# A change to a kernel

A Trainium2 kernel in raw Bass. Each change is traced through the code before it is run; then its result is given, and at the end why.

## The inputs

From the reference program:

~~~python
D_MODEL = 1024
BATCH = 1
SEQ = 256
DEPTH = 4
N_MIXERS = 3
N_GDN = (DEPTH + 2) // 3
N_SB = (DEPTH + 1) // 3
N_DSA = DEPTH // 3
D_FF = 2816
NORM_EPS = 1e-6
ROPE_THETA = 500000.0
Q_BLOCK = 128
GDN_HEADS = 8
GDN_HEAD_DIM = 128
GDN_DIM = GDN_HEADS * GDN_HEAD_DIM
GDN_CONV = 4
GDN_CHUNK = 64
GDN_IN = 4 * GDN_DIM + 2 * GDN_HEADS
SB_HEADS = 8
SB_HEAD_DIM = 128
SB_DIM = SB_HEADS * SB_HEAD_DIM
DSA_HEADS = 8
DSA_Q_RANK = 384
DSA_KV_RANK = 256
DSA_ROPE_DIM = 32
DSA_NOPE_DIM = 96
DSA_QK_DIM = DSA_ROPE_DIM + DSA_NOPE_DIM
DSA_V_DIM = 128
DSA_IDX_HEADS = 8
DSA_IDX_DIM = 64
DSA_TOPK_MAX = 256
DSA_IN = DSA_Q_RANK + DSA_KV_RANK + DSA_ROPE_DIM + DSA_IDX_DIM + DSA_IDX_HEADS
DEPTH_2 = 2
GLA_HEADS = 4
GLA_DK = 128
GLA_DV = 128
GLA_QK = GLA_HEADS * GLA_DK
GLA_V = GLA_HEADS * GLA_DV
GLA_GATE_RANK = 16
GLA_GATE_NORM = 16.0
GLA_CHUNK = 64
GMLP_GROUPS = 4
GMLP_GROUP_CH = 128
GMLP_WIDTH = GMLP_GROUPS * GMLP_GROUP_CH
GMLP_CHUNK = 128
MOBA_HEADS = 4
MOBA_HD = 128
def setup_inputs(seed=0):
    out = dict(first_inputs(seed))
    for name, value in second_inputs(seed + 1).items():
        if name != "x":
            out[name + "_2"] = value
    return out
def setup_inputs(seed=0):
    import zlib
    import numpy as np
    out = dict(_drawn_inputs(seed))
    spreads = {}
    factors = {'dsa_cq_norm': 3.186,
     'dsa_ckv_norm': 8.0,
     'dsa_kidx_norm': 3.281,
     'b_gate_2': 7.629,
     'gla_norm_w_2': 26.928,
     'gmlp_ln_g_2': 52.31,
     'gmlp_ln_b_2': 50.008,
     'gmlp_b_s_2': 2.996}
    for name, (base, spread) in spreads.items():
        noise = np.random.default_rng([zlib.crc32(name.encode()), seed]).standard_normal(out[name].shape)
        drawn = base * np.exp(spread * noise) if base else spread * noise
        out[name] = jnp.asarray(drawn.astype(out[name].dtype))
    for name, factor in factors.items():
        out[name] = (out[name] * factor).astype(out[name].dtype)
    return out
~~~

## The kernel

This version passes the check below. Parts that the changes do not touch are left out, as marked.

~~~python
from contextlib import ExitStack
import numpy as np
import concourse.bass as bass
from concourse import mybir
ALU = mybir.AluOpType
ACT = mybir.ActivationFunctionType
F32 = mybir.dt.float32
F32R = mybir.dt.float32r
I32 = mybir.dt.int32
AX = mybir.AxisListType.X
P = 128
D = 1024
S = 256
# ... lines 14 to 67 left out
class Queue:
    def __init__(self, name, sem):
        self.name, self.sem, self.ops, self.n, self.seen = name, sem, [], 0, {}
    def wait(self, *tokens):
        need = {}
        def add(t):
            if isinstance(t, list):
                for u in t:
                    add(u)
            elif t is not None and t[1]:
                need[t[0]] = max(need.get(t[0], 0), t[1])
        add(list(tokens))
# ... lines 80 to 108 left out
class Prog:
    def __init__(self, nc, ctx, ten):
# ... lines 111 to 129 left out
        self.xh = self.tensor("xh", [P, 8, S], F32R, at); at += 8192
        self.xl = self.tensor("xl", [P, 8, S], F32R, at); at += 8192
# ... lines 132 to 141 left out
    def restart(self):
# ... lines 143 to 158 left out
        self.lt = [None] * 8
# ... lines 160 to 191 left out
    def late_lt(self):
        return LateTokens(self.lt)
# ... lines 194 to 236 left out
    def _split_piece(self, p):
# ... lines 238 to 243 left out
        a = self.act(lambda e: e.activation(h, r, ACT.Copy), self.land[p], prev)
        b = self.dve(lambda e: e.tensor_tensor(l, r, h.bitcast(F32), ALU.subtract), self.land[p], a)
# ... lines 246 to 273 left out
    def bank(self):
# ... lines 275 to 279 left out
        self.held.add(i)
# ... lines 281 to 312 left out
                            o = o.rearrange("p (a b) -> p a b", a=2)
                        a, c = h_[:, k + j, xs], l_[:, k + j, xs]
                        first, final = k + j == 0, k + j == KT - 1
                        pe.wait(fr if first else None, wt, ltok[k + j] if isinstance(ltok, tuple) else ltok)
                        pe(lambda e, o=o, a=a, r=r1, f=first: e.matmul(o, a, r, start=f, stop=False), inc=False)
                        pe(lambda e, o=o, a=a, r=r2: e.matmul(o, a, r, start=False, stop=False), inc=False)
                        last[t][s] = pe(lambda e, o=o, a=c, r=r1, z=final: e.matmul(o, a, r, start=False, stop=z),
                                        inc=(final or (j == m - 1 and t == 1 and s == half - 1)))
                if (j % 2 or half == 2) and j < m - 1:
                    self.poll()
            self.done(pe.last())
            k += m
            self.poll()
        for t in range(2):
            for s in range(half):
                b, ps, _ = banks[t][s]
                evac(t, s, ps[:, 0:w], last[t][s], b)
    def projB(self, lhs, ltok, W, c0, nt, evac, KT=8):
        pe = self.pe
        h_, l_ = lhs
        i = 0
        late = None
        while i < nt:
            m = min(2, nt - i)
            assert KT * m * P <= PIECE
            v = W[0:KT * P, c0 + i * P:c0 + (i + m) * P].rearrange("(a p) n -> p a n", p=P)
            wh, wl, wt = self.use((KT, m * P), [(None, v)])
            b, ps, fr = self.bank()
            pe.wait(fr, wt)
            for k0 in range(0, KT, 4):
                for q in range(m):
                    o = ps[:, q * S:(q + 1) * S]
                    for k in range(k0, min(KT, k0 + 4)):
                        pe.wait(ltok[k] if isinstance(ltok, tuple) else ltok)
                        a1, a2 = wh[:, k, q * P:(q + 1) * P], wl[:, k, q * P:(q + 1) * P]
                        x1, x2 = h_[:, k, :], l_[:, k, :]
                        f, z = k == 0 and q == 0, k == KT - 1
                        pe(lambda e, o=o, a=a1, r=x1, f=f: e.matmul(o, a, r, start=f, stop=False, skip_group_check=True), inc=False)
                        pe(lambda e, o=o, a=a1, r=x2: e.matmul(o, a, r, start=False, stop=False, skip_group_check=True), inc=False)
                        tk = pe(lambda e, o=o, a=a2, r=x1, z=z: e.matmul(o, a, r, start=False, stop=z, skip_group_check=True), inc=z)
                if k0 + 4 >= KT:
                    self.done(pe.last())
                self.poll()
            if late is not None:
                late()
            late = lambda i=i, m=m, ps=ps, tk=tk, b=b: evac(i, m, ps[:, 0:m * S], tk, b)
            i += m
        late()
    def ac(self, out, in_, func, *tok, scale=1.0, bias=0.0, acc=None):
        return self.act(lambda e: e.activation(out, in_, func, scale=scale, bias=bias, accum_out=acc) if acc is not None
                        else e.activation(out, in_, func, scale=scale, bias=bias), *tok)
    def tt(self, out, a, b, op, *tok, q=None):
        return (q or self.dve)(lambda e: e.tensor_tensor(out, a, b, op), *tok)
    def ts(self, out, a, s1, s2, o0, o1, *tok, q=None):
        if o1 is None:
            return (q or self.dve)(lambda e: e.tensor_scalar(out, a, s1, None, o0), *tok)
        return (q or self.dve)(lambda e: e.tensor_scalar(out, a, s1, s2, o0, o1), *tok)
    def stt(self, out, a, s, b, o0, o1, *tok):
        return self.dve(lambda e: e.scalar_tensor_tensor(out, a, s, b, o0, o1), *tok)
    def cp(self, out, in_, *tok, q=None):
        if q is self.act:
            return self.ac(out, in_, ACT.Copy, *tok)
        return (q or self.dve)(lambda e: e.tensor_copy(out, in_), *tok)
    def mm(self, out, a, b, *tok, start=True, stop=True, inc=True):
        return self.pe(lambda e: e.matmul(out, a, b, start=start, stop=stop), *tok, inc=inc)
    def tr(self, out, a, *tok, inc=True):
        i = self.C(C_ID)
        return self.pe(lambda e: e.transpose(out, a, i), *tok, inc=inc)
    def xT(self, s, src, tok, g, bias=None):
        for k in (4 * s, 4 * s + 2):
            b, ps, fr = self.bank()
            self.pe.wait(fr, tok)
            for j in range(2):
                for t in range(2):
                    tk = self.tr(ps[:, j * S + t * P:j * S + (t + 1) * P], src[:, t, (k + j) * P:(k + j + 1) * P],
                                 inc=(j == 1 and t == 1))
            if bias is None:
                aa = [self.ac(self.xh[:, k + j, :], ps[:, j * S:(j + 1) * S], ACT.Copy, tk, scale=g(k + j)) for j in range(2)]
                for j in range(2):
                    z = self.stt(self.xl[:, k + j, :], ps[:, j * S:(j + 1) * S], g(k + j),
# ... lines 393 to 403 stand in the diff
        for t in range(2):
            self.sq = self.ac(self.junk[:, :], self.x[:, t, 512 * s:512 * s + 512], ACT.Square, self.xt[t, s],
                              self.act.last(), acc=self.st[:, 2 * s + t:2 * s + t + 1])
    def stats_end(self):
        st = self.st
        z = self.tt(st[:, 4:6], st[:, 0:2], st[:, 2:4], ALU.add, self.sq)
        self.act(lambda e: e.preload_act_table_set(SETX), inc=False)
        a = self.ac(st[:, 6:8], st[:, 4:6], ACT.Ln, z, scale=1.0 / D, bias=self.const[:, C_EPS:C_EPS + 1])
        self.rt = self.ac(st[:, 16:18], st[:, 6:8], ACT.Exp, a, self.dve.last(), scale=-0.5)
    def normed(self, s, gcol):
        self.xT(s, self.x, [self.xt[0, s], self.xt[1, s]], lambda k: self.vec[:, gcol + k:gcol + k + 1])
        self.stats(s)
        if s == 1:
            self.stats_end()
        yield
    def rows_r(self):
        d = self.junk[:, 0:256]
        z = None
        for t in range(2):
            z = self.ts(d[:, t * P:(t + 1) * P], self.C(C_ID), self.st[:, 16 + t:17 + t], None, ALU.mult, None, self.rt, self.sq)
        b, ps, fr = self.bank()
        tk = self.mm(ps[:, 0:256], self.C(C_ONE), d, fr, z)
        a = self.cp(self.rbc[:, :], ps[:, 0:256], tk, self.dve.last(), q=self.act)
        self.free(b, a)
        return a
    def tail(self, lhs, ltok, W, kts, half, nxt, keep=None):
        x = self.x
        for s in range(2):
            def evac(t, _, ps, tk, b, s=s):
                xs = x[:, t, s * 512:(s + 1) * 512]
                if keep is None:
                    z = self.stt(xs, ps, half, xs, ALU.mult, ALU.add, tk, self.xt.get((t, s)))
                else:
                    z = self.stt(xs, xs, keep, ps, ALU.mult, ALU.add, tk, self.xt.get((t, s)))
                self.free(b, z)
                self.xt[t, s] = z
                if nxt == "ln":
                    o = self.st[:, 64 + 12 * t + 6 * s:70 + 12 * t + 6 * s]
                    self.bn = self.dve(lambda e: e.bn_stats(o, xs), z)
            self.projA(lhs, ltok, W, 512 * s, 512, evac, kts=kts)
            if nxt == "rms":
                self.stats(s)
            elif nxt is not None and nxt != "ln":
                self.jobs.append(self.normed(s, nxt))
    def renorm(self, kind, g, b, grow, brow, last=False):
        x, st = self.x, self.st
        rt = [self.load(self.lrow[:, 0, :], grow.partition_broadcast(P), self.pool.last(), self.dve.last())]
        if brow is not None:
            rt.append(self.load(self.lrow[:, 1, :], brow.partition_broadcast(P), self.pool.last()))
        if kind == "rms":
            self.stats_end()
            sc, of, nt = st[:, 16:18], None, self.rt
        else:
            mv = st[:, 88:92].rearrange("p (t m) -> p t m", t=2)
            for t in range(2):
                z = self.dve(lambda e, t=t: e.bn_aggr(mv[:, t, :], st[:, 64 + 12 * t:76 + 12 * t]), self.bn)
            self.act(lambda e: e.preload_act_table_set(SETX), inc=False)
            a = self.ac(st[:, 92:94], mv[:, :, 1], ACT.Ln, z, bias=self.const[:, C_EPS + 1:C_EPS + 2])
            a = self.ac(st[:, 16:18], st[:, 92:94], ACT.Exp, a, scale=-0.5)
            z = self.stt(st[:, 94:96], mv[:, :, 0], -1.0, st[:, 16:18], ALU.mult, ALU.mult, a)
            sc, of, nt = st[:, 16:18], st[:, 94:96], z
        for s in range(2):
            for t in range(2):
                xs = x[:, t, 512 * s:512 * s + 512]
                if t == 0:
                    if of is None:
                        self.xt[t, s] = self.ts(xs, xs, sc[:, 0:1], None, ALU.mult, None, nt)
                    else:
                        self.xt[t, s] = self.ts(xs, xs, sc[:, 0:1], of[:, 0:1], ALU.mult, ALU.add, nt)
                else:
                    self.xt[t, s] = self.ac(xs, xs, ACT.Identity, nt, scale=sc[:, 1:2], bias=0.0 if of is None else of[:, 1:2])
        gf = lambda k: self.vec[:, g + k:g + k + 1]
        bf = None if b is None else (lambda k: self.vec[:, b + k:b + k + 1])
        if last:
            for s in range(2):
                self.rows(s, rt, b)
            return
        self.xT(0, x, [self.xt[0, 0], self.xt[1, 0]], gf, bf)
        self.rows(0, rt, b)
        def rest():
# ... lines 484 to 487 left out
    def rows(self, s, rt, b):
        for t in range(2):
# ... lines 490 to 492 left out
            if b is not None:
                z = self.tt(xs, xs, self.lrow[:, 1, 512 * s:512 * s + 512], ALU.add, z, q=q)
            self.xt[t, s] = z
    def rstd(self, xs, n, epsi, out, junk, *tok):
# ... lines 497 to 500 left out
        a = self.ac(self.st[:, 8:8 + m], ss, ACT.Ln, a, scale=1.0 / n, bias=self.const[:, C_EPS + epsi:C_EPS + epsi + 1])
        return self.ac(out, self.st[:, 8:8 + m], ACT.Exp, a, scale=-0.5)
    def toT(self, srcs, stok, dst_h, dst_l, KT, g=None, k0=0):
        out = []
        for k in range(0, KT, 2):
# ... lines 506 to 513 left out
            if g is None:
                o = dst_h[:, k0 + k:k0 + k + m, :]
                i = ps[:, 0:m * S].rearrange("p (a b) -> p a b", a=m)
                a = self.ac(o, i, ACT.Copy, tk)
                z = self.tt(dst_l[:, k0 + k:k0 + k + m, :], i, o.bitcast(F32), ALU.subtract, a, tk)
            else:
                for j in range(m):
                    a = self.ac(dst_h[:, k0 + k + j, :], ps[:, j * S:(j + 1) * S], ACT.Copy, tk, scale=g(k + j))
                for j in range(m):
                    z = self.stt(dst_l[:, k0 + k + j, :], ps[:, j * S:(j + 1) * S], g(k + j),
                                 dst_h[:, k0 + k + j, :].bitcast(F32), ALU.mult, ALU.subtract, a, tk)
# ... lines 525 to 527 left out
    def ffn(self, wgu, wdn, nxt):
# ... lines 529 to 539 left out
        def flush(keep):
            while len(pend) > keep:
# ... lines 542 to 552 left out
                a = self.ac(o, i, ACT.Copy, tk)
                z = self.tt(hl[:, 2 * c:2 * c + 2, :], i, o.bitcast(F32), ALU.subtract, a, tk)
                self.free(b, z)
                hts[2 * c] = hts[2 * c + 1] = [a, z]
        for c in range(11):
# ... lines 558 to 569 left out
            self.projA((self.xh, self.xl), self.late_lt(), wgu, 0, 512, evac, kts=8, src=src)
# ... lines 571 to 577 left out
    def gdn(self, i, w_in, w_out, nxt):
# ... lines 579 to 593 left out
        lt = self.late_lt()
# ... lines 595 to 601 left out
        X = (self.xh, self.xl)
# ... lines 603 to 607 left out
        self.projB(X, lt, w_in, 3984, 1, evba)
# ... lines 609 to 611 left out
        def gates():
# ... lines 613 to 616 left out
            for t in range(2):
                c = t * P + 112
                self.ts(T1[:, t, :], ps[:, c:c + 8], r[:, t:t + 1], None, ALU.mult, None, tk, self.rt, fe)
                z = self.stt(T2[:, t, :], ps[:, c + 8:c + 16], r[:, t:t + 1], dt, ALU.mult, ALU.add, tk, self.rt)
# ... lines 621 to 624 left out
            z = self.ts(B_, B_, 1.0, None, ALU.add, None, a)
# ... lines 626 to 628 left out
            a = self.ac(T1, T1, ACT.Ln, a, bias=1.0)
            yield
            z = self.stt(G_, T2, 0.0, T1, ALU.max, ALU.add, a)
# ... lines 632 to 643 left out
        def ev(first):
            def f(a0, m, ps, tk, b):
# ... lines 646 to 654 left out
                f_ = [self.ac(ca[:, q, :], ci[:, q, 0:256], ACT.Copy, a, fe, scale=col(0, q)) for q in range(m)]
                for tap in (1, 2, 3):
                    for q in range(m):
                        z = self.stt(ca[:, q, :], ci[:, q, tap:tap + 256], col(tap, q), ca[:, q, :], ALU.mult, ALU.add,
# ... lines 659 to 668 left out
        self.projB(X, lt, w_in, 1024, 8, ev(8))
        self.projB(X, lt, w_in, 0, 8, ev(0))
# ... lines 671 to 682 left out
        def norms():
# ... lines 684 to 689 left out
            def root(v, s1, sq, a):
                b, ps, fr = self.bank()
                tk = self.mm(ps[:, :], C(C_ONE), sq, a, fr)
                a = self.ac(sq, ps[:, :], ACT.Ln, tk, bias=self.const[:, C_EPS:C_EPS + 1])
# ... lines 694 to 720 left out
        def turn_rows():
# ... lines 722 to 731 left out
            for g in (0, 2, 1, 3):
# ... lines 733 to 736 left out
                for h in range(4):
                    z = self.ac(vb[:, t, (h0 + h) * P:(h0 + h + 1) * P], ps[:, h * P:(h + 1) * P], ACT.Copy, tk, fe, gt["b"],
# ... lines 739 to 742 left out
            for g in range(2):
# ... lines 744 to 751 left out
                for h in range(4):
                    z = self.ac(kd[:, (h0 + h) * P:(h0 + h + 1) * P], ps[:, h * P:(h + 1) * P], ACT.Copy, tk, at["keD"][g],
# ... lines 754 to 759 left out
        def prepare(g):
            t, h0 = g // 2, 4 * (g % 2)
            gb, fgb = slot()
            for h in range(4):
                z = self.ac(gb[:, h, :], C(C_ONE), ACT.Copy, gt["g"], fgb, scale=G_[:, t, h0 + h:h0 + h + 1])
# ... lines 765 to 772 left out
            for h in range(4):
                gcol = GC[:, t, h0 + h:h0 + h + 1]
                z1 = self.ts(d1[:, h, :], ps[:, h * P:(h + 1) * P], gcol, 0.0, ALU.subtract, ALU.max, tk, f1, gt["gc"])
            e1 = self.ac(d1[:, :, :], d1[:, :, :], ACT.Exp, z1, scale=-1.0)
            for h in range(4):
                gcol = GC[:, t, h0 + h:h0 + h + 1]
                z2 = self.ts(d2[:, h, :], ps[:, h * P:(h + 1) * P], gcol, 0.0, ALU.subtract, ALU.min, tk, f2)
            e2 = self.ac(d2[:, :, :], d2[:, :, :], ACT.Exp, z2)
            if t == 0:
                for h in range(4):
                    z2 = self.tt(KE[:, 0, h0 + h:h0 + h + 1], ps[:, h * P + 127:h * P + 128], GC[:, 0, h0 + h:h0 + h + 1], ALU.subtract, tk)
                self.free(b, z2)
                at["keD"][g] = self.ac(KE[:, 1, h0:h0 + 4], KE[:, 0, h0:h0 + 4], ACT.Exp, z2)
            else:
                er, f3 = slot()
                ert = self.ac(er[:, :, :], ps[:, :].rearrange("p (a b) -> p a b", a=4), ACT.Exp, tk, f3, z2)
                self.free(b, ert, z2)
# ... lines 790 to 837 left out
        def addto(bpt, base, bt_, op=ALU.add):
            b, ps, tk = bpt
            s, f = slot()
            if op is ALU.add:
                z = self.tt(s[:, :, :], ps, base, ALU.add, tk, bt_, f)
            else:
                z = self.stt(s[:, :, :], ps, -1.0, base, ALU.mult, ALU.add, tk, bt_, f)
# ... lines 845 to 847 left out
        ac = self.act
        def inverse(g):
# ... lines 850 to 854 left out
            rt = self.tt(L[:, :, :], L[:, :, :], D_[:, :, :], ALU.subtract, dtk, bp[2])
            DT, f = slot(); dtt = self.tt(DT[:, :, :], LT[:, :, :], C(C_BDU, 4), ALU.mult, ltt, f)
            give(LT, dtt)
            A, f = slot(); at_ = self.stt(A[:, :, :], D_[:, :, :], -1.0, C(C_ID, 4), ALU.mult, ALU.add, dtk, f)
# ... lines 859 to 863 left out
            b1t = self.tt(B1[:, :, :], D2T[:, :, :], C(C_ID, 4), ALU.add, d2tt, f)
# ... lines 865 to 910 left out
            T_, tt_ = addto(bp, Y2[:, :, :], y2t, op=ALU.subtract)
# ... lines 912 to 927 left out
        def apply(g):
# ... lines 929 to 955 left out
            for h in range(4):
                z1 = self.ac(u[:, h, :], ps[:, h * P:(h + 1) * P], ACT.Copy, tk, gt["be"], scale=BE[:, 1, h0 + h:h0 + h + 1])
            self.free(b, z1)
            vv = vb[:, 1, h0 * P:(h0 + 4) * P]
            z = self.tt(vv, vv, u[:, :, :].rearrange("p a b -> p (a b)"), ALU.subtract, z1)
# ... lines 961 to 983 left out
            a = self.ac(n, SS[:, :, h0:h0 + 4], ACT.Ln, a, scale=1.0 / P, bias=self.const[:, C_EPS:C_EPS + 1])
# ... lines 985 to 1011 left out
        self.projB(X, lt, w_in, 2048, 8, ev(16))
        self.lanes = 4
        zt = []
        def evz(s0):
            def f(t, s, ps, tk, b):
                a = self.ac(zs[:, t, s0 * 512:(s0 + 1) * 512], ps, ACT.Copy, tk, rin, self.rt, scale=r[:, t:t + 1])
# ... lines 1018 to 1020 left out
        for s0 in range(2):
            self.projA(X, lt, w_in, 3072 + 512 * s0, 512, evz(s0), kts=8)
# ... lines 1023 to 1031 left out
    def sba(self, w_in, w_out, nxt):
# ... lines 1033 to 1041 left out
        lt = self.late_lt()
# ... lines 1043 to 1062 left out
        def scores(h):
# ... lines 1064 to 1072 left out
            et[h] = self.ac(l_, e_, ACT.Ln, a, bias=1.0)
        def plus(h):
            z_, e_, l_, m_ = bufs[h % NB]
            d = self.stt(m_, z_, 0.0, l_, ALU.max, ALU.add, et[h])
            self.tt(m_[:, 0:P], m_[:, 0:P], C(C_SU), ALU.mult, d)
            mt[h] = self.tt(m_[:, 256:384], m_[:, 256:384], C(C_SU), ALU.mult, d)
        def sums(h):
# ... lines 1080 to 1085 left out
            d = self.tt(e_, z_, ps[:, 0:384], ALU.subtract, tk)
            self.free(b, d)
            d = self.ts(e_, e_, 0.0, None, ALU.min, None, d)
# ... lines 1089 to 1094 left out
        def values(h):
# ... lines 1096 to 1101 left out
            a = self.ac(oh[:, h, :], ps[:, 0:256], ACT.Copy, tk)
            z = self.tt(ol[:, h, :], ps[:, 0:256], oh[:, h, :].bitcast(F32), ALU.subtract, a, tk)
# ... lines 1104 to 1131 left out
        X = (self.xh, self.xl)
        self.projB(X, lt, w_in, 1024, 8, ev(8))
        self.jobs.append(heads())
        self.projB(X, lt, w_in, 0, 8, ev(0))
        for s0 in range(2):
            def evv(t, s, ps, tk, b, s0=s0):
                z = self.ac(v[:, t, s0 * 512:(s0 + 1) * 512], ps, ACT.Copy, tk, fe, self.rt, scale=r[:, t:t + 1])
                self.free(b, z)
                vt[s0].append(z)
            self.projA(X, lt, w_in, 2048 + 512 * s0, 512, evv, kts=8)
        self.drain()
        self.tail((oh, ol), ht, w_out, 8, 1.0, nxt)
    def attention(self, qT, kT, v, mask, heads, scale, oh, ol, o0, toks, ht):
# ... lines 1145 to 1149 left out
        def scores(h):
# ... lines 1151 to 1156 left out
            z1 = self.stt(s_[:, 0:P], ps[:, 0:P], scale, mask(0), ALU.mult, ALU.add, tk, s_free[h % 4])
            z2 = self.stt(s_[:, P:384], ps[:, P:384], scale, mask(1), ALU.mult, ALU.add, tk)
            self.free(b, z2)
            self.dve(lambda e: e.tensor_reduce(c[:, 0:1], s_[:, 0:P], AX, ALU.max, negate=True), z1)
            z = self.dve(lambda e: e.tensor_reduce(c[:, 1:2], s_[:, P:384], AX, ALU.max, negate=True), z2)
            self.ac(s_[:, 0:P], s_[:, 0:P], ACT.Exp, z, bias=c[:, 0:1], acc=c[:, 2:3])
            et[h] = self.ac(s_[:, P:384], s_[:, P:384], ACT.Exp, z, bias=c[:, 1:2], acc=c[:, 3:4])
        def scale_rows(h):
            s_, c = sb[h % 4], sm[:, 8 * h:8 * h + 8]
            z = self.dve(lambda e: e.reciprocal(c[:, 4:6], c[:, 2:4]), et[h])
            self.ts(s_[:, 0:P], s_[:, 0:P], c[:, 4:5], None, ALU.mult, None, z)
            nt[h] = self.ts(s_[:, P:384], s_[:, P:384], c[:, 5:6], None, ALU.mult, None, z)
# ... lines 1169 to 1178 left out
        def values(h):
# ... lines 1180 to 1184 left out
            a = self.ac(oh[:, o0 + h, :], ps[:, 0:256], ACT.Copy, tk)
            z = self.tt(ol[:, o0 + h, :], ps[:, 0:256], oh[:, o0 + h, :].bitcast(F32), ALU.subtract, a, tk)
# ... lines 1187 to 1199 left out
    def rope(self, v, cos, sin, half, tmp, *tok):
# ... lines 1201 to 1209 left out
        self.tt(x1, t[0], t[1], ALU.subtract, z)
        return self.tt(x2, t[2], t[3], ALU.add, z)
# ... lines 1212 to 1225 left out
    def dsa(self, W, w_uq, w_qidx, w_uk, w_uv, w_out, nxt):
# ... lines 1227 to 1244 left out
        lt = self.late_lt()
# ... lines 1246 to 1249 left out
        def evp(n, c0, w):
            def f(t, s, ps, tk, b):
                o = pj[:, t, c0:c0 + w]
                z = self.ac(o, ps, ACT.Copy, tk, fe, self.rt, scale=r[:, t:t + 1])
# ... lines 1254 to 1260 left out
        def square(n, c0, w, tok):
            for t in range(2):
                a = self.ac(junk[:, 0:w], pj[:, t, c0:c0 + w], ACT.Square, tok, self.act.last(), acc=st[:, 20 + 2 * n + t:21 + 2 * n + t])
            return self.ac(st[:, 28 + 2 * n:30 + 2 * n], st[:, 20 + 2 * n:22 + 2 * n], ACT.Ln, a, scale=1.0 / w, bias=cst[:, C_EPS:C_EPS + 1])
        def normq():
# ... lines 1266 to 1268 left out
            for t in range(2):
                v = pj[:, t, 0:384]
                z = self.ts(v, v, st[:, 36 + t:37 + t], None, ALU.mult, None, a)
# ... lines 1272 to 1274 left out
        def normk():
# ... lines 1276 to 1279 left out
            for t in range(2):
                v = pj[:, t, 384:640]
                zc = self.ts(v, v, st[:, 38 + t:39 + t], None, ALU.mult, None, a)
# ... lines 1283 to 1296 left out
            self.ts(pj[:, 0, 736:744], pj[:, 0, 736:744], float(8 ** -0.5 * 64 ** -0.5), None, ALU.mult, None, pt[1])
            at["w"] = self.ts(pj[:, 1, 736:744], pj[:, 1, 736:744], float(8 ** -0.5 * 64 ** -0.5), None, ALU.mult, None, pt[1])
# ... lines 1299 to 1305 left out
        X = (self.xh, self.xl)
        self.projA(X, lt, W, 0, 384, evp(0, 0, 384), kts=8)
        self.jobs.append(normq())
        self.projA(X, lt, W, 384, 360, evp(1, 384, 360), kts=8)
# ... lines 1310 to 1332 left out
        def turn_q():
            for t in range(2):
                q = ropes[t]
                z2 = self.rope(A4[:, t, :].rearrange("p (h d) -> p h d", h=8), q[:, 0:16], q[:, 16:32], 16, rt_[:, :, :, :], qtk)
                yield
            yield
            at["qT"] = self.headsT(A4, 8, A1, z2, act=True)
            yield
        def index():
            rr = [None, None]
            acc = None
            for h in range(8):
# ... lines 1345 to 1351 left out
                for t, sl in ((0, slice(0, P)), (1, slice(P, 384))):
                    w = pj[:, t, 736 + h:737 + h]
                    if h == 0:
                        z = self.ts(sc[:, sl], rl[j][:, sl], w, None, ALU.mult, None, a, at["w"], fe)
                    else:
                        z = self.stt(sc[:, sl], rl[j][:, sl], w, sc[:, sl], ALU.mult, ALU.add, a, at["w"], acc)
# ... lines 1358 to 1361 left out
            z = self.tt(sc[:, 0:P], sc[:, 0:P], C(C_NEG), ALU.add, acc)
            z = self.tt(sc[:, 256:384], sc[:, 256:384], C(C_NEG), ALU.add, acc, z)
# ... lines 1364 to 1376 left out
            for t, sl in both:
                z[t] = self.ts(wk[:, sl], wk[:, sl], GONE, NEG, ALU.not_equal, ALU.mult, z[t])
                z[t] = self.ts(sc[:, sl], sc[:, sl], NEG * 0.5, NEG, ALU.is_lt, ALU.mult, z[t])
# ... lines 1380 to 1416 left out
    def mixer2(self, l, W, wg, lng, lnb, ws, wb, wo, pos):
# ... lines 1418 to 1424 left out
        lt = self.late_lt()
        X = (self.xh, self.xl)
# ... lines 1427 to 1465 left out
        def angles():
            z = self.cp(pf, pi[:, :], ptk)
            for t in range(2):
                w0, w1 = wi[:, t, 0, :], wi[:, t, 3, :]
                z = a0 = self.ts(w0, cst[:, C_INV:C_INV + 16], pf[:, t:t + 1], None, ALU.mult, None, z)
                for n, off in ((1, 0.0), (0, 0.5)):
                    w2 = wi[:, t, 1 + n, :]
                    z = self.ts(w1, w0, float(np.float32(1 / (2 * np.pi))), 0.5 * off, ALU.mult, ALU.add, a0, z)
                    z = self.ts(w1, w1, 12582912.0, -12582912.0, ALU.add, ALU.add, z)
                    src = w0
                    for part in TWO_PI:
                        z = self.stt(w2, w1, -part, src, ALU.mult, ALU.add, z)
                        src = w2
                    if off:
                        z = self.ts(w2, w2, float(np.float32(np.pi / 2)), None, ALU.add, None, z)
                    z = self.ts(w2, w2, PI_LOW, -PI_LOW, ALU.min, ALU.max, z)
# ... lines 1482 to 1496 left out
        self.projB(X, lt, W, 2048, 1, evl)
        self.projB(X, lt, W, 0, 4, evf(gq))
# ... lines 1499 to 1502 left out
        def decays():
            for h in range(0, 4, 2):
# ... lines 1505 to 1507 left out
                for j in range(2):
                    z = self.ts(tb[:, h + j, :], ps[:, j * S:(j + 1) * S], vec[:, V_BG + 4 * l + h + j:V_BG + 4 * l + h + j + 1], None, ALU.add, None, tk, fe)
# ... lines 1510 to 1513 left out
            a = self.ac(t1[:, :, :], t1[:, :, :], ACT.Ln, a, bias=1.0)
            yield
            z = self.stt(t2[:, :, :], tb[:, :, :], 0.0, t1[:, :, :], ALU.min, ALU.subtract, a, fe)
            yield
            z = self.ts(t2[:, :, :], t2[:, :, :], 1.0 / 16, None, ALU.mult, None, z)
            for h in range(4):
                z1 = self.dve(lambda e, h=h: e.tensor_tensor_scan(tb[:, h, :], cst[:, C_RST:C_RST + 256], t2[:, h, :], 0.0, ALU.mult, ALU.add), z)
# ... lines 1521 to 1523 left out
            for h in range(4):
                for c in range(4):
                    a = self.ac(t1[:, h, 64 * c:64 * c + 64], tb[:, h, 64 * c:64 * c + 64], ACT.Exp, bt, scale=-1.0,
                                bias=tb[:, h, 64 * c + 63:64 * c + 64])
# ... lines 1528 to 1536 left out
        self.projB(X, lt, W, 512, 4, evf(gk))
        msk = [cst[:, C_G64 * P + 63:C_G64 * P + 64], cst[:, C_G64 * P + 127:C_G64 * P + 128]]
        def evv(t, s, ps, tk, b):
            for c in range(2):
                z = self.ts(gv[:, c, t, :], ps, msk[c], None, ALU.mult, None, tk, fe)
            self.free(b, z)
            vt.append(z)
        self.projA(X, lt, W, 1024, 512, evv, kts=8)
        def evg(t, s, ps, tk, b):
            a = self.ac(gg[:, t, :], ps, ACT.Copy, tk, fe)
            self.free(b, a)
            gt.append(a)
        self.projA(X, lt, W, 1536, 512, evg, kts=8)
# ... lines 1550 to 1552 left out
        def gla():
# ... lines 1554 to 1567 left out
            z2 = self.dve(lambda e: e.memset(t2[:, :, :], 0.0), zk)
            for c in range(4):
                d = t1 if c % 2 == 0 else t2
                zq2 = self.cp(v4(d)[:, :, c, :], v4(gq)[:, :, c, :], z1, z2, zq)
# ... lines 1572 to 1584 left out
            for c in range(3):
# ... lines 1586 to 1588 left out
                for h in range(4):
                    if c == 0:
                        z = self.cp(sta[:, h, 0, :], ps[:, h * P:(h + 1) * P], tk, lw)
                    else:
                        z = self.stt(sta[:, h, c, :], sta[:, h, c - 1, :], dec[:, h, c:c + 1], ps[:, h * P:(h + 1) * P], ALU.mult, ALU.add, tk, stt_, at["dec"])
# ... lines 1594 to 1596 left out
            vz = self.tt(gv[:, 0, :, :], gv[:, 0, :, :], gv[:, 1, :, :], ALU.add, tk, vt)
# ... lines 1598 to 1619 left out
            a = self.ac(st[:, 44:52], ss, ACT.Ln, a, scale=1.0 / P, bias=cst[:, C_EPS:C_EPS + 1])
# ... lines 1621 to 1632 left out
        for c, dst in ((0, gu), (1, gz)):
            def evm(t, s, ps, tk, b, dst=dst):
                a = self.ac(dst[:, t, :], ps, ACT.Copy, tk, fe)
                self.free(b, a)
                mt.append(a)
            self.projA(X, lt, W, 2064 + 512 * c, 512, evm, kts=8)
# ... lines 1639 to 1644 left out
        def gmlp():
# ... lines 1646 to 1648 left out
            for t in range(2):
                a = self.ac(junk, y[:, t, :], ACT.Copy, mt, self.act.last(), acc=st[:, 52 + t:53 + t])
            z = self.ts(st[:, 54:56], st[:, 52:54], -1.0 / 512, None, ALU.mult, None, a)
            yield
            for t in range(2):
                z1 = self.ts(y[:, t, :], y[:, t, :], st[:, 54 + t:55 + t], None, ALU.add, None, z, a)
            yield
            for t in range(2):
                a = self.ac(junk, y[:, t, :], ACT.Square, z1, self.act.last(), acc=st[:, 56 + t:57 + t])
            a = self.ac(st[:, 58:60], st[:, 56:58], ACT.Ln, a, scale=1.0 / 512, bias=cst[:, C_EPS + 1:C_EPS + 2])
            a = self.ac(st[:, 60:62], st[:, 58:60], ACT.Exp, a, scale=-0.5)
            yield
            for t in range(2):
                z = self.stt(y[:, t, :], y[:, t, :], st[:, 60 + t:61 + t], rows[:, 0, :], ALU.mult, ALU.mult, a, r1)
            yield
            for t in range(2):
                z = self.tt(y[:, t, :], y[:, t, :], rows[:, 1, :], ALU.add, z, r2)
            b, ps, fr = self.bank()
            for g in range(4):
                tk = self.tr(ps[:, g * P:(g + 1) * P], wS[:, g, :], fr, r3, inc=(g == 3))
            wz = self.tt(wT[:, :, :], ps[:, :].rearrange("p (a b) -> p a b", a=4), C(C_UT, 4), ALU.mult, tk, fe)
            self.free(b, wz)
            yield
            yield
            for t in range(2):
                b, ps, fr = self.bank()
                for g in range(4):
                    tk = self.mm(ps[:, g * P:(g + 1) * P], wT[:, g, :], gz[:, t, g * P:(g + 1) * P], fr, z, wz, inc=(g == 3))
                for g in range(4):
                    u_ = gu[:, t, g * P:(g + 1) * P]
                    zz = self.stt(u_, ps[:, g * P:(g + 1) * P], vec[:, V_BS + 4 * l + g:V_BS + 4 * l + g + 1], u_, ALU.add, ALU.mult, tk, mt)
                self.free(b, zz)
                yield
            yield
            while "gla" not in at:
                yield
            self.act.wait(at["gla"])
            self.dve.wait(at["gla"])
            bl[1].extend(self.toT([gu[:, 0, :], gu[:, 1, :]], zz, brh, brl, 4, k0=4))
            at["gmlp"] = self.now()
            yield
        self.jobs.append(gmlp())
        self.lanes = 2
        tks = []
        for c, dst in ((0, qq), (1, kk), (2, vv)):
            def evo(t, s, ps, tk, b, dst=dst):
                a = self.cp(dst[:, t, :], ps, tk, fe, q=self.act)
                self.free(b, a)
                tks.append(a)
            self.projA(X, lt, W, 3088 + 512 * c, 512, evo, kts=8)
        self.drain()
        self.lanes = 1
        def moba():
            z = []
            for y in (qq, kk):
                for t in range(2):
                    z.append(self.rope(y[:, t, :].rearrange("p (h d) -> p h d", h=4), cs[:, t, 0, :], cs[:, t, 1, :], 16, tmp, tks, sins))
                yield
            g = at["gla"]
            self.act.wait(g)
            self.dve.wait(g)
            self.top = top
            qT = self.alloc("oqT", [P, 4, S])
            kT = self.alloc("okT", [P, 4, S])
            at_ = self.headsT(qq, 4, qT, z)
            yield
            at_ += self.headsT(kk, 4, kT, z)
            yield
            a = self.attention(qT, kT, vv, lambda t: C(C_NEG) if t == 0 else mask1[:, :], 4, float(P) ** -0.5,
                               brh, brl, 8, [*at_, *tks, mk], bl[2])
            for _ in a:
                assert self.top <= top2
                yield
                yield
        self.jobs.append(moba())
        fe = at["gla"] + at["gmlp"]
        self.top = top2
        y = self.alloc("yy", [P, 2, D])
        sg = [self.alloc(f"ysg{j}", [P, 512]) for j in range(4)]
        assert self.top <= top3
        n = [0, 0]
        sr = [None] * 4
# ... lines 1731 to 1736 stand in the diff
            yield
        for br in range(3):
            for s0 in range(2):
                sgt = {}
                def evs(t, s, ps, tk, b):
                    j = n[0] % 4
                    n[0] += 1
                    a = self.ac(sg[j][:, :], ps, ACT.Exp, tk, sr[j], fe, scale=-1.0)
                    self.free(b, a)
                    a = self.ac(sg[j][:, :], sg[j][:, :], ACT.Ln, a, bias=1.0)
                    a = self.ac(sg[j][:, :], sg[j][:, :], ACT.Exp, a, scale=-1.0)
                    sgt[t] = (j, a)
                self.projA(X, lt, W, 4624 + D * br + 512 * s0, 512, evs, kts=8)
                if br == 2 and s0 == 0:
                    self.drain()
                def evy(t, s, ps, tk, b):
                    j, z = sgt[t]
                    ys = y[:, t, 512 * s0:512 * s0 + 512]
                    if br == 0:
                        z = self.tt(ys, ps, sg[j][:, :], ALU.mult, tk, z, fe)
                        self.free(b, z)
                    else:
                        z = self.tt(sg[j][:, :], ps, sg[j][:, :], ALU.mult, tk, z)
                        self.free(b, z)
                        z = self.tt(ys, ys, sg[j][:, :], ALU.add, z, yt[t, s0])
                    sr[j] = z
                    yt[t, s0] = z
                k0 = 4 * br
                self.projA((brh[:, k0:k0 + 4, :], brl[:, k0:k0 + 4, :]), bl[br], wb[br], 512 * s0, 512, evy, kts=4)
                if br == 2:
                    self.jobs.append(turned(s0))
        self.tail((brh, brl), LateTokens(hts), wo, 8, 1.0, "ln", keep=ALPHA)
    def ffn2(self, w1, w2):
        self.soft()
        fe = self.now()
        self.top = self.scr
        x = self.x
        NH = 2
        hh = self.alloc("fhh", [P, 32, S], F32R)
        hl = self.alloc("fhl", [P, 32, S], F32R)
        hb = [self.alloc(f"fhb{i}", [P, 512]) for i in range(NH)]
        lt = self.late_lt()
        rd = [None] * NH
        n = [0]
        pend, hts = [], [None] * 32
        def flush(keep):
            while len(pend) > keep:
                c, toks, slots = pend.pop(0)
                for q in range(2):
                    b, ps, fr = self.bank()
                    self.pe.wait(fr, toks)
                    for j in range(2):
                        for t in range(2):
                            tk = self.tr(ps[:, j * S + t * P:j * S + (t + 1) * P], hb[slots[t]][:, (2 * q + j) * P:(2 * q + j + 1) * P],
                                         inc=(j == 1 and t == 1))
                    i = ps[:, :].rearrange("p (a b) -> p a b", a=2)
                    o = hh[:, 4 * c + 2 * q:4 * c + 2 * q + 2, :]
                    a = self.ac(o, i, ACT.Copy, tk)
                    z = self.tt(hl[:, 4 * c + 2 * q:4 * c + 2 * q + 2, :], i, o.bitcast(F32), ALU.subtract, a, tk)
                    self.free(b, z)
                    hts[4 * c + 2 * q] = hts[4 * c + 2 * q + 1] = [a, z]
                for t in range(2):
                    rd[slots[t]] = tk
        for c in range(8):
            toks, slots = [], []
            def evac(t, s, ps, tk, b):
                if t == 0:
                    flush(0)
                i = n[0] % NH
                n[0] += 1
                a = self.ac(hb[i][:, :], ps, ACT.Relu, tk, rd[i])
                self.free(b, a)
                a = self.ac(hb[i][:, :], hb[i][:, :], ACT.Square, a)
                toks.append(a)
                slots.append(i)
            self.projA((self.xh, self.xl), lt, w1, 512 * c, 512, evac, kts=8)
            pend.append((c, toks, slots))
        def rest():
            flush(0)
            yield
# ... lines 1817 to 1933 left out
~~~

## The check

Each version is built for the chip and then run in the instruction-level simulator with its race detector on. The run must end, and the outputs must be finite and agree with the reference within bounds. A version can fail by a data race, a semaphore race, a deadlock, NaN or inf, wrong values, a read of memory that it has not written, or a refusal by the build. The simulator fills memory that was never written with NaN and refuses most reads of bytes that still belong to an earlier tile.

## Change 1, to the kernel above

~~~diff
--- before.py
+++ after.py
@@ -393,11 +393,12 @@
                                  self.xh[:, k + j, :].bitcast(F32), ALU.mult, ALU.subtract, aa[1])
                     self.lt[k + j] = [aa[j], z]
             else:
+                aa = [self.ac(self.xh[:, k + j, :], ps[:, j * S:(j + 1) * S], ACT.Identity, tk, scale=g(k + j), bias=bias(k + j)) for j in range(2)]
                 for j in range(2):
                     y = self.junk[:, j * S:(j + 1) * S]
-                    z = self.ts(y, ps[:, j * S:(j + 1) * S], g(k + j), bias(k + j), ALU.mult, ALU.add, tk, self.lt[(k + j + 6) % 8] if k + j >= 2 else None)
-                    a = self.ac(self.xh[:, k + j, :], y, ACT.Copy, z)
-                    z2 = self.tt(self.xl[:, k + j, :], y, self.xh[:, k + j, :].bitcast(F32), ALU.subtract, a)
+                    a = aa[1]
+                    z = self.ts(y, ps[:, j * S:(j + 1) * S], g(k + j), bias(k + j), ALU.mult, ALU.add, tk, a, self.lt[(k + j + 6) % 8] if k + j >= 2 else None)
+                    z2 = self.tt(self.xl[:, k + j, :], y, self.xh[:, k + j, :].bitcast(F32), ALU.subtract, a, z)
                     self.lt[k + j] = [a, z2]
             self.free(b, z)
     def stats(self, s):
@@ -1731,6 +1732,7 @@
         yt = {}
         hts = [None] * 8
         def turned(s0):
+            yield
             t = self.toT([y[:, 0, 512 * s0:512 * s0 + 512], y[:, 1, 512 * s0:512 * s0 + 512]], [yt[0, s0], yt[1, s0]],
                          brh, brl, 4, k0=4 * s0)
             hts[4 * s0:4 * s0 + 4] = [t] * 4
~~~

### Trace

1. The diff, hunk by hunk.
 - `xT`, bias branch: two ACT `Identity` activations now write `xh[:, k+j, :]` straight from `ps[:, j*S:(j+1)*S]`, with `g` as scale and `bias` as bias.
 - Same branch: the ACT `Copy` from `junk` is gone; `ts` into `junk` gains a wait on `aa[1]`; the subtract into `xl` waits on `a, z`; `lt[k+j]` becomes `[aa[1], z2]`.
 - `turned(s0)`: a bare `yield` precedes `toT`, so `hts[4*s0:4*s0+4]` is filled one job step later.

2. Operands. ACT reads fp32 PSUM and writes F32R `xh`, as the non-bias branch does. Scale and bias are `[P,1]` columns of `vec`; the Trainium skill's page "ScalarE: Activation LUTs" allows per-partition pointers for both. `renorm` already issues `Identity` with column scale and bias. The remaining question is whether ACT is ordered after the load of the bias column, formerly read there by DVE. The load is in left-out lines. In the "ln" path, ACT's `Ln` waits on DVE `z` from `bn_aggr`, so a load that DVE had waited for earlier also precedes ACT. No printed line shows a separate late load of `vec`.

3. PSUM bank, k=0. Four transposes write 512 columns; the last gives `tk`. Both ACT reads wait `tk`. Do ACT and DVE then collide in the bank? `ts` for j=0 waits `a = aa[1]`, which is after both ACT reads, since ACT is strict FIFO. No ACT read of the bank follows. `self.free(b, z)` uses the j=1 `ts`, which is after `aa[1]` and after the j=0 `ts`. The next owner therefore waits for all four reads. Closed by the added `a`.

4. `xh` overwrite. Previously ACT waited `z`, which followed earlier DVE work. Now it waits only `tk`. Could an old reader remain? PE matmuls reading old `xh` precede the transposes in PE order, and matmuls complete in order. The old DVE subtract that read `xh` had its token in `lt`, which PE waited for before projecting; `tk` comes after that. Ordering is transitive, so it closes.

5. `junk`. For k+j=0 and 1, `ts` has its former wait on `tk` plus `aa[1]`. For k+j=2 it waits `lt[0]`, for 3 `lt[1]`, for 4 `lt[2]`, for 7 `lt[5]`; each contains the `z2` that read the same half. The only reader is now DVE `z2`, with a wait on `z`, so the same-engine read after write has its semaphore. Removing the ACT reader leaves no unguarded access.

6. Values. ACT computes scale*x+bias with one rounding and DVE with a multiply and an add. `xh` may differ from a rounding of `junk` by a tiny amount, but `xl = y - xh` takes up that difference; the sum remains `y`. `lt[k]` holding `aa[1]` is stronger than `aa[0]`. No error of size.

7. `turned(0)`. It is appended after the br=2, s0=0 `evy` projection, with earlier jobs drained just before. The gate projection for s0=1 has kts=8, then the kts=4 projection follows; both poll after pieces. The generator needs a step to the new yield, one for `toT`, and presumably one to finish. At least six polls are available if pieces are four deep. `hts[0:4]` is set before `tail`.

8. `turned(1)`. It is appended right before `self.tail((brh, brl), LateTokens(hts), ...)`. Does `projA` ask for `hts[4]` while it is still `None`? `add` ignores `None`, which would drop the wait. Count polls before k=4. With m=4: one at j=1 (`j % 2` and j<3), one after the piece: two. With m=2: one after each piece, two. With m=8: at j=1 and j=3, two. The first poll reaches the new yield, the second runs `toT` and assigns `hts[4:8]`. The matmul at k=4 then finds its tokens. The margin is exactly one poll smaller and now nil. `poll` and `LateTokens` are left out; this assumes that each poll steps the head job, with `turned(0)` already gone by step 7.

9. Cycle and data in that delay. PE order is k=0..3 matmuls, transposes of `y`, then k=4 waiting on ACT/DVE, which wait on those transposes: no cycle. `toT` writes `brh[:, 4:8]`, last read by br=1; its `tk` follows those matmuls. The tail holds two accumulator banks, leaving others for `toT`. `y` is not rewritten before the transposes, and `yt[t,1]` is already set by `evy`. The `s0` argument is bound per call, so delay does not change it.

10. Weighing. The bias branch is ordered by `aa[1]`, `tk`, `z` and, for `junk`, the `lt` tokens. The riskiest access is the tail's read of `brh[:, 4]`, closed by `hts[4*s0:4*s0 + 4] = [t] * 4` running on the second poll before k=4. If an unseen rule made a poll skip, wrong values would come first. The printed lines forecast a pass.

Verdict before the run: it passes the check (chance of passing: 85 in 100).

### Result

The version passed the check.

## Why change 1 passed

A near version failed with a data race:

~~~text
PsumBankConflict: PSUM bank conflict (core 0): DVE READ(ps2) and the earlier Activation READ(ps2) both use PSUM bank 2, partitions 0-31, and nothing orders them: the earlier instruction is Activation instruction #1498 and engine DVE is only synchronized with Activation instructions through #1497.
Prior Instruction I-25302 : ACT Activation out=[dt.float32r@xh_8_57_set+256:[[2048, 128], [1, 256]]] in=[dt.float32@ps2_set+256:[[512, 128], [1, 256]], dt.float32@vec_1_50_set+330:[[385, 128], [1, 1]], dt.float32@vec_1_50_set+314:[[385, 128], [1, 1]], 0] func=ActivationFunctionType.Identity  update:S[s_act]++1
[cut]
~~~

From that version to this one:

~~~diff
--- before.py
+++ after.py
@@ -394,9 +394,10 @@
                     self.lt[k + j] = [aa[j], z]
             else:
+                aa = [self.ac(self.xh[:, k + j, :], ps[:, j * S:(j + 1) * S], ACT.Identity, tk, scale=g(k + j), bias=bias(k + j)) for j in range(2)]
                 for j in range(2):
                     y = self.junk[:, j * S:(j + 1) * S]
-                    a = self.ac(self.xh[:, k + j, :], ps[:, j * S:(j + 1) * S], ACT.Identity, tk, scale=g(k + j), bias=bias(k + j))
+                    a = aa[1]
                     z = self.ts(y, ps[:, j * S:(j + 1) * S], g(k + j), bias(k + j), ALU.mult, ALU.add, tk, a, self.lt[(k + j + 6) % 8] if k + j >= 2 else None)
-                    z2 = self.tt(self.xl[:, k + j, :], y, self.xh[:, k + j, :].bitcast(F32), ALU.subtract, a)
+                    z2 = self.tt(self.xl[:, k + j, :], y, self.xh[:, k + j, :].bitcast(F32), ALU.subtract, a, z)
                     self.lt[k + j] = [a, z2]
             self.free(b, z)
~~~

The easiest place to break is the PSUM bank that the bias branch of `xT` reads from two engines. Both ACT `Identity` activations are now built before the loop, and each DVE `ts` that reads `ps` waits on `a = aa[1]`. ACT is strict FIFO and `aa[1]` is the later token, so no ACT read of that bank is outstanding when DVE starts. The deciding rule, in the message and on the skill's PSUM page, is that two engines on the same bank and quadrant must be ordered, even read against read and at disjoint columns.

The near version issued one `Identity` per trip of `j`. The j=0 `ts` waited only for the j=0 activation, while the j=1 activation had no dependence on that `ts`. The message shows this: the prior ACT instruction reads `ps2_set+256`, the j=1 half, and is #1498, while DVE is synchronized only through #1497. The DVE read is therefore likely the j=0 `ts`; its operands are cut.

The added `z` in the subtract gives the same-engine read of `junk` an explicit wait. The message does not concern that wait. `self.free(b, z)` hands on the j=1 `ts`, which follows both ACT reads and the j=0 `ts`.

On a chip. No chip run of this version is shown, and a pass in the simulator leaves that open.

The trace in hindsight. The forecast was right. Step 3 decided it, closing the bank conflict with the added `a`. Step 5's "only reader is now DVE `z2`" holds within `xT`; `junk` is also written by `stats` and used by `rows_r`, which the step does not treat. Step 8's count for m=4 and m=2 agrees with the printed poll conditions, but its "margin is exactly one poll smaller and now nil" rests on `poll`, `LateTokens` and the piece size, all left out. Step 7's "presumably one to finish" follows from the printed `yield` that closes `turned`, provided that each poll takes one step of the job; step 2's load of `vec` is unseen. The pass settles, for the simulator, the doubts about the `vec` load and about `hts[4:8]` being set in time; the margin in polls remains unmeasured.

To carry over. When a per-item read of a shared PSUM bank moves to another engine inside a loop, check the first item's reader on one engine against the last item's reader on the other: same-item waits leave that pair unordered, even for two reads of disjoint columns.
